# A change to a kernel

A Trainium2 kernel in Tile. Each change is traced through the code before it is run; then its result is given, and at the end why.

## The inputs

From the reference program:

~~~python
D_MODEL = 1024
BATCH = 1
SEQ = 256
DEPTH = 1
N_MEM = 256
SC_WIDTH = D_MODEL
SC_KERNEL = 3
CF_WIDTH = D_MODEL
CF_KERNEL = 31
XA_HEADS = 4
XA_HEAD_DIM = D_MODEL // XA_HEADS
PEER_HEADS = 8
PEER_NKEYS = 128
PEER_TOPK = 16
PEER_QDIM = 256
PEER_HALF = PEER_QDIM // 2
PEER_EXPERTS = PEER_NKEYS * PEER_NKEYS
PEER_CHUNK = 128
IN_COLS = 3 * SC_WIDTH + 2 * CF_WIDTH + 2 * D_MODEL
EPS = 1e-6
N_HEADS_A = 8
N_KV_A = 2
HEAD_DIM_A = 64
WINDOW = 128
BLOCK = 128
N_HEADS_B = 8
QK_NOPE = 64
QK_ROPE = 32
V_DIM_B = 64
Q_LORA = 256
KV_LORA = 128
ROPE_THETA = 10000.0
D_FF = 4 * D_MODEL
WIDTH_A = N_HEADS_A * HEAD_DIM_A
WIDTH_B = N_HEADS_B * V_DIM_B
KV_WIDTH_A = N_KV_A * HEAD_DIM_A
Q_HEAD_B = QK_NOPE + QK_ROPE
KV_HEAD_B = QK_NOPE + V_DIM_B
SPLITS = (D_MODEL, D_MODEL, WIDTH_A, KV_WIDTH_A, KV_WIDTH_A, Q_LORA, KV_LORA, QK_ROPE)
D_IN = int(sum(SPLITS))
SPLIT_IDX = tuple(int(i) for i in np.cumsum(SPLITS)[:-1])
_drawn_inputs = setup_inputs
def setup_inputs(seed=0):
    out = dict(first_inputs(seed))
    for name, value in second_inputs(seed + 1).items():
        if name != "x":
            out[name + "_2"] = value
    return out
def setup_inputs(seed=0):
    import zlib
    import numpy as np
    out = dict(_drawn_inputs(seed))
    spreads = {}
    factors = {'cf_b_pw1': 2.769,
     'cf_ln_g': 2.745,
     'cf_ln_b': 2.704,
     'norm_xa_g': 5.932,
     'norm_mem_g': 4.809,
     'q_a_norm_2': 7.439,
     'kv_a_norm_2': 4.657,
     'post_norm_mix_2': 3.743,
     'pre_norm_mlp_2': 12.825,
     'post_norm_mlp_2': 16.539,
     'sinks_2': 5.993}
    for name, (base, spread) in spreads.items():
        noise = np.random.default_rng([zlib.crc32(name.encode()), seed]).standard_normal(out[name].shape)
        drawn = base * np.exp(spread * noise) if base else spread * noise
        out[name] = __import__('jax').numpy.asarray(drawn.astype(out[name].dtype))
    for name, factor in factors.items():
        out[name] = (out[name] * factor).astype(out[name].dtype)
    return out
~~~

## The kernel

This version passes the check below. Parts that the changes do not touch are left out, as marked.

~~~python
from collections import deque
from contextlib import ExitStack
import numpy as np
import concourse.bass as bass
import concourse.tile as tile
from concourse import mybir
from concourse._compat import with_exitstack
import concourse._compat as _compat
def _quiet(msg, *args, **kwargs):
    kwargs.pop("level", None)
_compat.warn_once_per_call_stack = _quiet
_compat.log.warn_once_per_call_stack = _quiet
# ... lines 13 to 18 left out
OP = mybir.AluOpType
AX = mybir.AxisListType
PSUM = bass.MemoryType.PSUM
D = 1024
S = 256
KT = 8
EPS = 1e-6
# ... lines 26 to 37 left out
CC = {"ident": 0, "sel": 128, "mask": 256, "mdiag": 384, "iota": 640, "freq": 768, "sign": 769}
NCONST = 770
class Op:
    __slots__ = ("eng", "cost", "fn", "deps", "ev", "chain")
    def __init__(self, eng, cost, fn=None, deps=(), ev=None, chain=True):
        if fn is None:
            cost, fn = 0.0, cost
        self.eng, self.cost, self.fn, self.deps, self.ev, self.chain = eng, cost, fn, deps, ev, chain
# ... lines 46 to 50 left out
class Sched:
# ... lines 52 to 54 left out
        self.ev = {}
# ... lines 56 to 61 left out
    def est(self, co):
        op = co.op
        t = co.ready if op.chain else co.last
# ... lines 65 to 73 left out
        for eng, cost, bias in op.eng:
            st = max(t, self.vt[eng])
            if best is None or st + cost + bias < best[0]:
                best = (st + cost + bias, st, eng, cost)
        return best[1:]
    def emit(self, co, st, eng, cost):
# ... lines 80 to 84 left out
        self.vt[eng] = st + cost
        fin = st + cost + self.LAT
        if op.chain:
# ... lines 88 to 94 left out
    def pick(self, horizon):
        best = None
        for co in self.cos:
# ... lines 98 to 100 left out
            st, eng, cost = e
            if st >= horizon and not (eng == "pe" and st <= self.vt["pe"]):
                continue
            key = st + co.prio
            if best is None or key < best[0]:
                best = (key, co, st, eng, cost)
# ... lines 107 to 120 left out
        return max((self.ev[e] for e in evs), default=0.0)
# ... lines 122 to 140 left out
def c_dve(n, ap=0, fast=False):
    return 66 + n / (1.92 if fast else 0.96) + 60 * ap
def c_act(n, ap=0):
    return 93 + n / 1.2 + 93 * ap
# ... lines 145 to 149 left out
def tile_kernel(ctx, tc, A, out, dbg=None):
    nc = tc.nc
    V, ACT, POOL, PE, SP = nc.vector, nc.scalar, nc.gpsimd, nc.tensor, nc.sync
    ENG = {"dve": V, "pool": POOL, "act": ACT}
    sch = Sched()
    cpool = ctx.enter_context(tc.tile_pool(name="const", bufs=1))
# ... lines 156 to 165 left out
        mmlog.append(None)
        return mm.tile([128, 512], F32, tag="mm", name="mmb")
    def msb():
        return ms.tile([128, 512], F32, tag="ms", name="msb")
    def tt(o, a, b, op):
        return lambda e="dve": ENG[e].tensor_tensor(o, a, b, op=op)
    def act(o, a, f, **kw):
        return lambda e="act": ACT.activation(o, a, f, **kw)
    def either(n):
# ... lines 175 to 181 stand in the diff
    def vcol(name, j=0, w=1):
# ... lines 183 to 189 stand in the diff
    def keep_warm(n, deps):
        def f():
            wb = msb()
            for _ in range(n):
                PE.matmul(wb[:, 0:128], onesD, onesD, start=True, stop=True)
        sch.pe(214.0 * n, list(deps), f)
    units = []
    state = {"load": 0, "split": 0, "done": 0, "t": {}}
    def done(i):
# ... lines 199 to 201 left out
    def split_gen(u):
# ... lines 203 to 205 left out
        yield Op("act", c_act(1024), lambda: ACT.activation(h, w, AF.Copy), deps=u["wdep"], ev=("H", u["i"]))
        l = wpool.tile([128, 8, 128], FR, tag="wl", bufs=NL, name="wl")
        u["L"] = l
        yield Op((("pool", 2303.0, u.get("bias", -2000.0)), ("dve", c_dve(1024), 0.0)),
                 lambda e: ENG[e].tensor_tensor(l, w, h.bitcast(F32), op=OP.subtract), ev=("L", u["i"]))
    def split_halves(u):
# ... lines 212 to 215 left out
        for q in range(2):
            r = slice(4 * q, 4 * q + 4)
            yield Op("act", c_act(512), act(h[:, r], w[:, r], AF.Copy), deps=u["wdep"][q:] or u["wdep"], ev=("H", i, q))
        for q in range(2):
            r = slice(4 * q, 4 * q + 4)
            yield Op((("pool", c_pool(512), 0.0), ("dve", c_dve(512), 0.0)),
                     tt(l[:, r], w[:, r], h[:, r].bitcast(F32), OP.subtract), deps=[("H", i, q)], chain=False,
# ... lines 223 to 225 left out
    def ahead(i):
        while state["load"] < len(units) and state["load"] <= i + 3:
# ... lines 228 to 235 left out
            SP.dma_start(w, u["src"])
            st = max(sch.vt["sp"], sch.ev[lev(n - NW)] if n >= NW else 0.0)
            sch.vt["sp"] = st + 1400.0
            sch.ev[("W", n)] = st + 3400.0
# ... lines 240 to 251 left out
    def lin(u, mov, post, deps=(), M=128):
# ... lines 253 to 263 left out
    def blk(u, ks, deps, first, last, low=True, high=True):
        i, p = u["i"], u["p"]
        def f():
            n = 0
            todo = []
            for k in ks:
                xh, xl = u["mov"](k)
                if high:
                    todo += [(u["H"][:, k, :], xh), (u["H"][:, k, :], xl)]
            if low:
                for k in ks:
                    todo.append((u["L"][:, k, :], u["mov"](k)[0]))
            for a, b in todo:
                PE.matmul(p[:, :S], a, b, start=first and n == 0, stop=last and n == len(todo) - 1)
                n += 1
# ... lines 279 to 309 left out
        for k in range(nearly, 8):
            blk(u, [k], [kdeps(k)], False, k == 7)
            blk(v, [k], [kdeps(k)], False, k == 7)
        finish(u)
        finish(v)
    def sumsq_step(tmp_pool, acc, src, k, deps, ev, sq=None):
        if k == 0:
            yield Op("act", c_act(S), act(acc, src, AF.Square), deps=deps, ev=ev)
        else:
# ... lines 319 to 334 stand in the diff
    def hl_gain(H, L, src, g, n, hev, lev, deps=()):
        yield Op("act", c_act(n, 1), act(H, src, AF.Copy, scale=g), deps=deps, ev=hev)
        yield Op("dve", c_dve(n, 1),
# ... lines 338 to 344 stand in the diff
    x = P1.tile([128, 8, S], F32, name="x")
    mem = P1.tile([128, 8, S], F32, tag="m8", name="mem")
    e0 = [epool.tile([128, 8, S], FR, tag=t, name="e0" + t) for t in ("e0a", "e0b")]
    sqT = P1.tile([128, 8, S], F32, tag="gc", name="sqT")
    R0 = T1.tile([128, S], F32, tag="R", bufs=3, name="R0")
    def start():
        u = units[0]
        u["w"] = wpool.tile([128, 8, 128], F32, tag="w", bufs=NW, name="w")
        u["halves"], u["wdep"] = True, [("W", 0, 0), ("W", 0, 1)]
        SP.dma_start(x[:, 0:2], A["xT"][:, 0:2])
        SP.dma_start(u["w"][:, 0:4], u["src"][:, 0:4])
        SP.dma_start(u["w"][:, 4:8], u["src"][:, 4:8])
        for c in range(1, 4):
            SP.dma_start(x[:, 2 * c:2 * c + 2], A["xT"][:, 2 * c:2 * c + 2])
        for c in range(4):
            sch.ev["x", c] = 2900.0 + 750.0 * c + (1500.0 if c else 0.0)
        sch.ev["W", 0, 0], sch.ev["W", 0, 1] = 3650.0, 4400.0
        sch.vt["sp"] = 5200.0
        state["load"] = state["split"] = 1
        sch.spawn(split_halves(u), prio=-200.0, ready=0.0)
        keep_warm(NWARM, ())
        ACT.dma_start(vec[:, 24:], A["vec"][:, 24:])
        sch.spawn(warm(), ready=0.0)
        for k in range(8):
            sch.spawn(prep0(k), ready=3000.0, prio=10.0 * k)
        sch.spawn(stat0(), ready=3000.0, prio=60.0)
        sch.spawn(later(), ready=50000.0)
    def later():
        yield Op("act", c_act(128), act(identr, ident, AF.Copy))
        yield Op("dve", c_dve(8), tt(g12, vcol("final_g", 0, 8), vcol("pre_mix", 0, 8), OP.mult))
    def prep0(k):
        g = vcol("norm_mix_g", k)
        yield Op((("act", c_act(S, 1), 0.0), ("dve", c_dve(S, 1, True), 0.0)),
                 lambda e: act(e0[0][:, k], x[:, k], AF.Copy, scale=g)() if e == "act" else
# ... lines 379 to 381 left out
    def pair_sumsq(src, deps):
        acc = sqT[:, 0:2]
        for c in range(4):
            t = sqT[:, 2 * c:2 * c + 2]
            y = src[:, 2 * c:2 * c + 2]
            yield Op((("act", c_act(512), 0.0), ("pool", c_pool(512), 0.0)), lambda e, t=t, y=y:
                     ACT.activation(t, y, AF.Square) if e == "act" else POOL.tensor_tensor(t, y, y, op=OP.mult),
                     deps=deps(c), chain=False)
# ... lines 390 to 394 left out
        yield from rstd(sqT[:, 0], R0, (), "R0")
    memHL = P1.tile([128, 2, 8, S], FR, tag="mHL", name="memHL")
    Rm = T1.tile([128, S], F32, tag="R", bufs=3, name="Rm")
    def stat_mem():
        yield from pair_sumsq(mem, lambda c: ())
        yield from rstd(sqT[:, 0], Rm, (), "Rm")
    def prep_mem(k):
        t = T1.tile([128, S], F32, tag="mt", bufs=2, name="mt")
        yield Op(either(S), tt(t, mem[:, k], Rm, OP.mult), deps=["Rm"])
        yield from hl_gain(memHL[:, 0, k], memHL[:, 1, k], t, vcol("norm_mem_g", k), S, None, ("mem", k))
    def mem_part(c):
        if c == 4:
            SP.dma_start(cst, A["cst"])
            return
        SP.dma_start(mem[:, 2 * c:2 * c + 2], A["memT"][:, 2 * c:2 * c + 2])
        sch.vt["sp"] += 750.0
        if c < 3:
            return
        t = max(sch.vt["sp"], sch.vt["pe"]) + 3000.0
        sch.spawn(stat_mem(), ready=t, prio=400.0)
        def lane(ks):
            for k in ks:
                yield from prep_mem(k)
        for i in range(2):
            sch.spawn(lane(range(i, 8, 2)), ready=t, prio=400.0)
    def xg(k):
        return e0[0][:, k], e0[1][:, k]
    def mulR(p, R, dst, rdep, ev=None):
        return Op("dve", c_dve(S), tt(dst, p[:, :S], R, OP.mult), deps=[rdep], ev=ev)
    glu = P1.tile([128, 8, 30 + S], F32, name="glu")
    cc = P1.tile([128, 8, S], F32, name="cc")
    POOL.memset(glu[:, :, 0:30], 0.0)
# ... lines 427 to 438 left out
    def plain(p, dst, ev=None):
        return Op("act", c_act(S), act(dst, p[:, :S], AF.Copy), ev=ev)
# ... lines 441 to 446 left out
    def post_g(j):
        def g(p):
# ... lines 449 to 454 left out
            yield Op("act", c_act(S, 1), act(t, src, AF.Sigmoid, bias=vcol("b_pw1", 8 + j)))
# ... lines 456 to 469 left out
    def post_x(j):
        def g(p):
# ... lines 472 to 474 left out
            yield Op("pool", 40.0, lambda: POOL.memset(b[:, 0:2], 0.0))
# ... lines 476 to 491 left out
    def post_gate(key, j):
        def g(p):
            yield Op("act", c_act(S), act(gates[key][:, j], p[:, :S], AF.Sigmoid), ev=(key, j))
# ... lines 495 to 508 left out
    def layer_norm():
        acc = T1.tile([128, S], F32, tag="acc", name="accl")
        M0 = T1.tile([128, S], F32, tag="R", bufs=3, name="M0")
        Rl = T1.tile([128, S], F32, tag="R", bufs=3, name="Rl")
        ln["mu"], ln["R"] = M0, Rl
# ... lines 514 to 517 left out
        def f():
            b[0] = msb()
            PE.matmul(b[0][:, :S], onesD, acc, start=True, stop=True)
        yield Op("pe", 430.0, f)
        yield Op("act", c_act(S), lambda: ACT.activation(M0, b[0][:, :S], AF.Copy, scale=8.0 / 7.0), ev="M0")
        acc2 = T1.tile([128, S], F32, tag="acc", name="acc2")
        t7 = T1.tile([128, S], F32, tag="mt", bufs=2, name="t7")
        for j in range(8):
            t = t7 if j == 7 else T1.tile([128, S], F32, tag="cfa", bufs=3, name="cm")
            yield Op("dve" if j == 7 else either(S), *((c_dve(S),) if j == 7 else ()), tt(t, cc[:, j], M0, OP.subtract),
                     deps=[("cc", j)], chain=False, ev="t7" if j == 7 else None)
# ... lines 529 to 532 left out
        c = [None, None]
        def f1():
            c[0], c[1] = msb(), msb()
            PE.matmul(c[0][:, :S], onesD, t7, start=True, stop=True)
            PE.matmul(c[1][:, :S], onesD, acc2, start=True, stop=True)
        yield Op("pe", 860.0, f1)
        d2 = T1.tile([128, S], F32, tag="cfa", bufs=3, name="d2")
        yield Op("dve", c_dve(S), lambda: V.tensor_tensor(M0, M0, c[0][:, :S], op=OP.add), ev="mu")
        yield Op("act", c_act(S), lambda: ACT.activation(d2, c[0][:, :S], AF.Square), chain=False)
# ... lines 542 to 548 stand in the diff
        yield Op(either(S), lambda e="dve": ENG[e].tensor_tensor(cc[:, j], cc[:, j], ln["R"], op=OP.mult), deps=["Rl"])
        yield Op("act", c_act(S, 2), act(cc[:, j], cc[:, j], AF.Silu, scale=vcol("ln_g", j), bias=vcol("ln_b", j)))
        yield Op("act", c_act(S), act(cfHL[:, 0, j], cc[:, j], AF.Copy))
        yield Op("dve", c_dve(S), tt(cfHL[:, 1, j], cc[:, j], cfHL[:, 0, j].bitcast(F32), OP.subtract), ev=("cf", j))
    kHL = P1.tile([128, 2, 8, S], FR, name="kHL")
    vHL = P1.tile([128, 2, 2, D], FR, name="vHL")
    def mov_mem(k):
        return memHL[:, 0, k], memHL[:, 1, k]
    def post_k(n):
        def g(p):
            yield Op("act", c_act(S), act(kHL[:, 0, n], p[:, :S], AF.Copy))
# ... lines 560 to 562 left out
    def go_v(n):
        b = None
        for q in range(2):
# ... lines 566 to 573 left out
            def f(low):
                for m in range(2):
                    o = b[:, m * S:(m + 1) * S]
                    for k in range(4):
                        lh = memHL[:, 0, 4 * q + k, m * 128:(m + 1) * 128]
                        ll = memHL[:, 1, 4 * q + k, m * 128:(m + 1) * 128]
                        if not low:
                            PE.matmul(o, lh, wh[:, k], start=m == 0 and q == 0 and k == 0, stop=False,
                                      skip_group_check=True)
                            PE.matmul(o, ll, wh[:, k], start=False, stop=False, skip_group_check=True)
                        else:
                            PE.matmul(o, lh, wl[:, k], start=False, stop=q == 1 and k == 3, skip_group_check=True)
# ... lines 586 to 590 left out
    def post_v(n):
        def g(p):
# ... lines 593 to 595 left out
            yield Op("act", c_act(512), act(H, src, AF.Copy))
            yield Op("dve", c_dve(512), tt(L, src, H.bitcast(F32), OP.subtract), ev=("v", n))
        return g
    W = A
# ... lines 600 to 612 left out
    for i, (key, j) in enumerate(order2):
# ... lines 614 to 650 left out
    first = True
    sch.spawn(layer_norm(), prio=0.0)
    start()
    for key, j in order:
# ... lines 655 to 657 left out
        if first:
            go_k(u, lambda k: ("xg", k))
            first = False
        else:
            go(u)
    for i, (key, j) in enumerate(order2):
# ... lines 664 to 705 left out
    R1 = T1.tile([128, S], F32, tag="R", bufs=3, name="R1")
    def post_res(n, xt, H, L, gname, acc, ev, stat_ev, tmp, spill=None):
# ... lines 708 to 724 left out
    if dbg is not None and "x_mix" in dbg:
        sch.need([("s1", 7)])
        SP.dma_start(dbg["x_mix"], x)
# ... lines 728 to 736 left out
    def head_xa(h):
        b = {}
        def scores():
            p = b["s"] = msb()
            for t in range(2):
                n = 0
                for e in (2 * h, 2 * h + 1):
                    for a, c in ((0, 0), (0, 1), (1, 0)):
                        PE.matmul(p[:, t * S:(t + 1) * S], qHL[:, a, e, t * 128:(t + 1) * 128], kHL[:, c, e],
# ... lines 746 to 753 left out
        for t in range(2):
            yield Op("act", c_act(S, 2), lambda t=t: ACT.activation(
                pr[:, t], b["s"][:, t * S:(t + 1) * S], AF.Exp, scale=0.0625, bias=mx[:, 2 + t:3 + t],
                accum_out=mx[:, 4 + t:5 + t]))
        yield Op("dve", 80.0, lambda: V.reciprocal(mx[:, 6:8], mx[:, 4:6]))
# ... lines 759 to 761 left out
        def tr():
            p = b["t"] = msb()
            for m in range(2):
                for t in range(2):
                    PE.transpose(p[:, m * S + t * 128:m * S + (t + 1) * 128], pr[:, t, m * 128:(m + 1) * 128], ident)
        yield Op("pe", 4 * 215.0, tr)
        pT = pTs[:, h % 2]
        yield Op("act", c_act(512), lambda: ACT.activation(pT[:, 0], b["t"].rearrange("p (m t) -> p m t", m=2),
                                                           AF.Copy))
        yield Op("dve", c_dve(512), lambda: V.tensor_tensor(
            pT[:, 1], b["t"].rearrange("p (m t) -> p m t", m=2), pT[:, 0].bitcast(F32), op=OP.subtract))
        def ov():
            p = b["o"] = msb()
            for i in range(2):
                e = 2 * h + i
                n = 0
                for m in range(2):
                    for a, c in ((0, 0), (0, 1), (1, 0)):
                        PE.matmul(p[:, i * S:(i + 1) * S], vHL[:, a, m, e * 128:(e + 1) * 128], pT[:, c, m],
# ... lines 781 to 784 left out
        yield Op("act", c_act(512), lambda: ACT.activation(oA[:, 2 * h:2 * h + 2], src(), AF.Copy))
# ... lines 786 to 799 left out
    acc2 = cpool.tile([128, S], F32, name="accp")
    RpD = cpool.tile([128, 384], F32, name="RpD")
# ... lines 802 to 813 left out
    hT = cpool.tile([128, 2, S], F32, name="hT")
# ... lines 815 to 822 left out
    if dbg is not None and "p1" in dbg:
        SP.dma_start(dbg["p1"], x)
# ... lines 825 to 833 left out
    SP.dma_start(skF, A["subkeys"])
# ... lines 835 to 854 left out
    iota = cst[:, CC["iota"]:CC["iota"] + 128]
    def prep_sk():
        yield Op("act", c_act(256), act(skHL[:, 0], skF, AF.Copy))
# ... lines 858 to 860 left out
    def post_pq(n):
        h, q = divmod(n, 2)
        def g(p):
# ... lines 864 to 866 left out
            def f():
                if q == 0:
                    hb[h] = msb()
                b = hb[h]
                for t_ in range(2):
                    c0 = (t_ * 2 + q) * 128
                    for i, (a, c) in enumerate(((0, 0), (1, 0), (0, 1))):
                        PE.matmul(b[:, c0:c0 + 128], pqF[:, n, a, t_ * 128:(t_ + 1) * 128], skHL[:, c, q],
                                  start=i == 0, stop=i == 2)
            yield Op("pe", c_mm(128, 6), f, deps=["sk"])
            if q == 1:
                yield Op("act", c_act(512), lambda: ACT.activation(
                    scr[:, h * 512:(h + 1) * 512], hb[h], AF.Copy), ev=("sco", h))
        return g
    def top16(val, idx, src, tmp, n, ev=None, deps=()):
        yield Op("dve", c_dve(n), lambda: V.max(val[:, 0:8], src), deps=deps)
        yield Op("dve", c_dve(n), lambda: V.max_index(idx[:, 0:8], val[:, 0:8], src), chain=False)
        yield Op("dve", c_dve(n), lambda: V.match_replace(tmp, val[:, 0:8], src, LOW), chain=False)
        yield Op("dve", c_dve(n), lambda: V.max(val[:, 8:16], tmp))
        yield Op("dve", c_dve(n), lambda: V.max_index(idx[:, 8:16], val[:, 8:16], tmp), ev=ev)
    def topk_head(h):
        for t in range(2):
# ... lines 889 to 892 left out
            yield Op("dve", c_dve(256), lambda c=c, t=t: V.tensor_tensor(
                c.rearrange("p (a b) -> p a b", a=16), TS[:, t, h, 0][:, :, None].to_broadcast([128, 16, 16]),
                TS[:, t, h, 1][:, None, :].to_broadcast([128, 16, 16]), op=OP.add))
            yield from top16(FS[:, t, h], FP[:, t, h], c, cscr[t], 256, ev=("fin", h, t))
    def select(t):
        deps = [("fin", h, t) for h in range(8)]
        fs = FS[:, t]
        g3 = GF[:, t].rearrange("p (h r) -> p h r", h=8)
        yield Op("dve", c_dve(128), lambda: V.tensor_tensor(
            g3, fs, fs[:, :, 0:1].to_broadcast([128, 8, 16]), op=OP.subtract), deps=deps)
# ... lines 903 to 905 left out
        yield Op("dve", 130.0, lambda: V.reciprocal(sm, sm))
        yield Op("dve", c_dve(128), lambda: V.tensor_tensor(
            g3, g3, sm[:, :, None].to_broadcast([128, 8, 16]), op=OP.mult))
# ... lines 909 to 914 left out
        for q, (pos, dst) in enumerate(((AFi, IF), (BFi, JF))):
            for c in range(2):
                eq = EQ[c].rearrange("p (s r) -> p s r", r=16)
                eq4 = EQ[c].rearrange("p (h s r) -> p h s r", h=4, r=16)
                yield Op("dve", c_dve(1024), lambda eq=eq, pos=pos, c=c: V.tensor_tensor(
                    eq, pos[:, t, c * 64:(c + 1) * 64][:, :, None].to_broadcast([128, 64, 16]),
                    iota[:, None, 0:16].to_broadcast([128, 64, 16]), op=OP.is_equal))
                yield Op(either(1024), lambda e, eq4=eq4, c=c, q=q: ENG[e].tensor_tensor(
                    eq4, eq4, TIF[:, t, 4 * c:4 * c + 4, q][:, :, None, :].to_broadcast([128, 4, 16, 16]),
# ... lines 924 to 927 left out
        def f():
            b[0] = msb()
            for i, s in enumerate((IF, JF, GF)):
                PE.transpose(b[0][:, i * 128:(i + 1) * 128], s[:, t], ident)
        yield Op("pe", 3 * 215.0, f)
        cs = slice(t * 128, (t + 1) * 128)
        yield Op("act", c_act(128), lambda: ACT.activation(sel["i"][:, cs], b[0][:, 0:128], AF.Copy))
        yield Op("act", c_act(128), lambda: ACT.activation(sel["j"][:, cs], b[0][:, 128:256], AF.Copy))
        r = EQ[0][:, 0:128]
        yield Op("act", c_act(128), lambda: ACT.activation(sel[0][:, cs], b[0][:, 256:384], AF.Copy, scale=GS))
# ... lines 938 to 953 left out
    for i, key in enumerate(("i", "j", 0, 1)):
        sel[key] = sm_[:, i * S:(i + 1) * S]
    iotax = sm_[:, 5 * S:9 * S].rearrange("p (n t) -> p n t", t=8)
    def prep_iota():
        yield Op("dve", c_dve(1024), lambda: V.tensor_copy(iotax, iota[:, :, None].to_broadcast([128, 128, 8])),
# ... lines 959 to 969 left out
    def gbatch(hh, t0, pool):
# ... lines 971 to 976 left out
        bc = lambda v, n: v[:, None, sl].to_broadcast([128, n, 8])
# ... lines 978 to 985 left out
        def f():
            b[0] = pool()
            for t in range(8):
                for i in range(2):
                    PE.matmul(b[0][:, t * 64:(t + 1) * 64], ohJ[:, :, t], gI[i][:, :, t], start=i == 0, stop=i == 1)
# ... lines 991 to 1004 left out
    for n in range(128):
# ... lines 1006 to 1008 left out
        if n == 64:
            sch.need([("U", 62), ("sel", 0), ("sel", 1)])
            if dbg is not None and "scr" in dbg:
                SP.dma_start(dbg["scr"].rearrange("p a b -> p (a b)"), scr[:, 4608:6656])
# ... lines 1013 to 1018 left out
    if dbg is not None and "U1" in dbg:
        SP.dma_start(dbg["U1"], Ah[1][:, 40:48])
    sch.need([("Z", 0, t0) for t0 in range(0, 256, 8)])
    if dbg is not None and "Z0" in dbg:
        SP.dma_start(dbg["Z0"], Ah[0][:, 40:48])
# ... lines 1024 to 1031 left out
    def z_split(n):
        src = Ah[n // 64][:, n % 64]
        H, L = zs(n)
        deps = [("Z", n // 64, t0) for t0 in range(0, 256, 8)] if n >= 64 else ()
        yield Op("act", c_act(S), act(H, src, AF.Copy), deps=deps)
        yield Op("dve", c_dve(S), tt(L, src, H.bitcast(F32), OP.subtract), ev=("zz", n))
    def distances():
# ... lines 1039 to 1043 left out
        for i, (op, arg) in enumerate(((OP.arith_shift_right, 12), (OP.bitwise_and, 4095))):
# ... lines 1045 to 1056 left out
    def acc_unit(u, n, accs, opH, opL, deps, first, last):
        ahead(u["i"])
        sch.need([("H", u["i"])])
        def f(low):
            def h():
                for d in range(8):
                    o = accs[d // 2][:, (d % 2) * S:(d % 2 + 1) * S]
                    if not low:
                        PE.matmul(o, u["H"][:, d, :], opH, start=first and d % 2 == 0, stop=False,
                                  skip_group_check=True)
                        PE.matmul(o, u["H"][:, d, :], opL, start=False, stop=False, skip_group_check=True)
                    else:
                        PE.matmul(o, u["L"][:, d, :], opH, start=False, stop=last, skip_group_check=True)
            return h
# ... lines 1071 to 1076 left out
    pos_cols = bass.AP(tensor=A["pos"].tensor, offset=A["pos"].offset, ap=[[1, 128], [128, 2]])
    pos_rows = bass.AP(tensor=A["pos"].tensor, offset=A["pos"].offset, ap=[[0, 128], [1, S]])
# ... lines 1079 to 1088 left out
    def angles():
# ... lines 1090 to 1092 left out
        yield Op("dve", c_dve(S, 1), lambda: V.tensor_scalar(
            ang, ang, cst[:, CC["freq"]:CC["freq"] + 1], None, op0=OP.mult))
        for scale in (32768.0, 1.0):
            yield Op("dve", c_dve(S), lambda scale=scale: V.tensor_scalar(
                kk, ang, float(1.0 / (TWO_PI * scale)), None, op0=OP.mult))
            yield Op("dve", c_dve(S), lambda: V.tensor_scalar(kk, kk, MAGIC, None, op0=OP.add))
            yield Op("dve", c_dve(S), lambda: V.tensor_scalar(kk, kk, -MAGIC, None, op0=OP.add))
            for c in parts:
                yield Op("dve", c_dve(S), lambda c=c, scale=scale: V.scalar_tensor_tensor(
                    ang, kk, -c * scale, ang, op0=OP.mult, op1=OP.add))
# ... lines 1103 to 1107 left out
        yield Op("act", c_act(S, 1), act(sinT, ang, AF.Sin, scale=cst[:, CC["sign"]:CC["sign"] + 1]), ev="cos")
# ... lines 1109 to 1113 left out
    def acc_last(us, accs, ops, depsl, bank_done):
# ... lines 1115 to 1117 left out
        for b in range(4):
            def f(b=b):
                for u, (opH, opL) in zip(us, ops):
                    for d in (2 * b, 2 * b + 1):
                        o = accs[b][:, (d % 2) * S:(d % 2 + 1) * S]
                        for w, x in (("H", opH), ("H", opL), ("L", opH)):
                            PE.matmul(o, u[w][:, d, :], x, start=False, stop=u is us[-1] and w == "L",
                                      skip_group_check=True)
# ... lines 1126 to 1133 left out
    for n in range(128 - NLAST):
        if n in (8, 14, 20, 26):
            c = (n - 8) // 6
            SP.dma_start(xr[:, 2 * c:2 * c + 2], xd[:, 2 * c:2 * c + 2])
        if n == 72:
            angS[0] = epool.tile([128, 8, S], F32, tag="e0a", name="angS")
            SP.dma_start(angS[0][:, 0].bitcast(I32), pos_rows)
            SP.dma_start(angS[0][:, 4, 0:2].bitcast(I32), pos_cols)
# ... lines 1142 to 1166 left out
    def x1_squares(i):
        acc = (aS1, aS2)[i]
        for b in range(4):
            t = acc if b == 0 else T3.tile([128, 2, S], F32, tag="sg", bufs=3, name="sg")
            deps = [("x1", 2 * b), ("x1", 2 * b + 1)]
            if i == 0:
                yield Op("act", c_act(512), act(t, x1[:, 2 * b:2 * b + 2], AF.Square), deps=deps, chain=False)
            else:
                for q in range(2):
                    yield Op("act", c_act(S, 1), act(t[:, q], x1[:, 2 * b + q], AF.Square,
                                                     scale=vcol("final_g", 2 * b + q)), deps=deps, chain=False)
            if b:
                yield Op(either(512), tt(acc, acc, t, OP.add), ev=("aS", i, b))
    def x1_stats():
# ... lines 1181 to 1183 left out
        def f():
            b[0], b[1] = vacc[0], vacc[1]
            PE.matmul(b[0][:, :S], onesD, aS1[:, 0], start=True, stop=True)
            PE.matmul(b[1][:, :S], onesD, aS2[:, 0], start=True, stop=True)
        yield Op("pe", 860.0, f)
        yield Op("act", c_act(S), lambda: ACT.activation(RA, b[0][:, :S], AF.Identity, bias=epsc[:, 0:1]))
        yield Op("dve", c_dve(S), lambda: V.scalar_tensor_tensor(
            RR, RA, EPS, b[1][:, :S], op0=OP.mult, op1=OP.add))
        yield Op("act", 310.0, act(RR, RR, AF.Sqrt))
        yield Op("dve", 1670.0, lambda: V.reciprocal(RR, RR), ev="RR")
        yield Op("act", 310.0, act(RA, RA, AF.Sqrt))
        yield Op("dve", 1670.0, lambda: V.reciprocal(RA, RA), ev="RA")
# ... lines 1196 to 1205 left out
    if dbg is not None and "x1" in dbg:
        sch.need([("x1", 7)])
        SP.dma_start(dbg["x1"], x1)
    if dbg is not None and "xn" in dbg:
        sch.need([("xn", 7)])
        SP.dma_start(dbg["xn"], xn)
# ... lines 1212 to 1215 left out
    def setup3():
        yield Op("act", c_act(128), act(selr, cst[:, CC["sel"]:CC["sel"] + 128], AF.Copy))
        yield Op("act", c_act(128), act(mdr, cst[:, CC["mdiag"]:CC["mdiag"] + 128], AF.Copy), ev="mdr")
# ... lines 1219 to 1236 left out
    def clear():
        for t, ev in ((krM, "clr"), (kaM, "cla")):
            yield Op("pool", 1800.0, lambda t=t: POOL.memset(t.bitcast(F32), 0.0), ev=ev)
        for t, ev in zip(knM, ("cln0", "cln1")):
            for h in range(2):
                yield Op("pool", 900.0, lambda t=t, h=h: POOL.memset(t[:, 4 * h:4 * h + 4].bitcast(F32), 0.0),
# ... lines 1243 to 1248 left out
    def post_cq(i):
        def g(p):
# ... lines 1251 to 1254 left out
            if i == 1:
                yield from rstd(accq, Rq, [("sq", 1)], "Rq", scale=float(D // 256), bank=lambda: vacc[0])
# ... lines 1257 to 1259 left out
    def post_ckv(p):
# ... lines 1261 to 1264 left out
        yield from rstd(a, Rk, (), "Rk", scale=float(D // 128), bank=lambda: vacc[1])
        yield Op(either(S), tt(t, t, Rk, OP.mult))
        yield from hl_gain(ckHL[:, 0], ckHL[:, 1], t, vcol("kv_a_g"), S, None, "ckv")
    def post_kr(p):
# ... lines 1269 to 1271 left out
        yield Op(either(S), tt(t, t, csk, OP.mult), deps=["csk"])
        yield from hl(kk[:, 0], kk[:, 1], t, S, None, None)
        b = [None]
        def f():
            b[0] = vacc[2]
            for i in range(2):
                PE.matmul(b[0][:, :S], selr, kk[:, i], start=i == 0, stop=i == 1)
        yield Op("pe", c_mm(S, 2), f, deps=["mdr", ("qa", 0)])
        for q in range(4):
            r = slice(32 * q, 32 * q + 32)
            yield Op("act", c_act(S), lambda r=r, q=q: ACT.activation(krM[r, 0, q], b[0][r, :S], AF.Copy),
# ... lines 1283 to 1291 left out
    def post_ka(p):
        t = tmp3()
        yield mulR(p, RR, t, "RR")
        for q in range(2):
            r = slice(64 * q, 64 * q + 64)
            yield Op("act", c_act(S), lambda r=r, q=q: ACT.activation(kaM[r, 0, q], t[r], AF.Copy),
# ... lines 1298 to 1300 left out
    def post_va(p):
# ... lines 1302 to 1304 left out
        def f():
            b[0] = vacc[3]
            for i in range(2):
                PE.transpose(b[0][:, i * 128:(i + 1) * 128], t[:, i * 128:(i + 1) * 128], ident)
        yield Op("pe", 430.0, f, deps=[("qa", 1)])
        src = lambda: b[0][:, :S].rearrange("p (s c) -> p s c", s=2)
        yield Op("act", c_act(S), lambda: ACT.activation(vaP[:, 0], src(), AF.Copy))
# ... lines 1312 to 1331 left out
    def tail(lane, pev, free, scale):
# ... lines 1333 to 1338 left out
        yield Op("dve", 70.0, lambda: V.tensor_scalar(mx[:, 2:4], mx[:, 0:2], -scale, None, op0=OP.mult))
        for i in range(2):
            last = i == 1
            yield Op("act", c_act(256 - 128 * i, 2), lambda i=i: ACT.activation(
                pr[:, dst[i][0]:dst[i][1]], src[:, sl[i][0]:sl[i][1]], AF.Exp, scale=scale, bias=mx[:, 2 + i:3 + i],
                accum_out=mx[:, 4 + i:5 + i]), ev=("ex",) + pev if last else None)
        yield Op("dve", 80.0, lambda: V.reciprocal(mx[:, 6:8], mx[:, 4:6]))
# ... lines 1346 to 1349 left out
        def tr():
            for i, c in enumerate((257, 1, 129)):
                PE.transpose(b[:, i * 128:(i + 1) * 128], pr[:, c:c + 128], ident)
        yield Op("pe", 3 * 215.0, tr)
        yield Op("act", c_act(384), lambda: ACT.activation(pT[:, 0], b[:, 0:384], AF.Copy), deps=free)
        yield Op("dve", c_dve(384), lambda: V.tensor_tensor(
            pT[:, 1], b[:, 0:384], pT[:, 0].bitcast(F32), op=OP.subtract), ev=("pt",) + pev)
    def head_a(h, lane, pev, free):
        i, kv = h % 4, h // 4
        pr, b = prT[:, lane], LB[lane]
        yield Op("dve", c_dve(384), lambda: V.scalar_tensor_tensor(
            pr[:, 1:385], dist, -(2.0 ** -(h + 1)), cst[:, CC["mask"]:CC["mask"] + 384], op0=OP.mult, op1=OP.add))
        yield Op("dve", 70.0, lambda: V.tensor_copy(pr[:, 0:386:385], vcol("sinks", h).to_broadcast([128, 2])))
        def f():
            for t, o, w in ((1, 0, 256), (0, 256, 128)):
                for n, (a, c) in enumerate(((0, 0), (0, 1), (1, 0))):
                    PE.matmul(b[:, o:o + w], qaHL[:, a, i, t * 128:(t + 1) * 128], kaM[:, c, kv, 0:w],
                              start=n == 0, stop=n == 2)
        yield Op("pe", c_mm(S, 3) + c_mm(S, 3), f, deps=[("qa", i), "ka"] + (free if lane % 2 == 0 or pev[1] < 2 else []),
                 chain=False)
# ... lines 1370 to 1372 left out
    def head_b(h, lane, pev, free):
        b = LB[lane]
        def f():
            for t, o, w in ((1, 0, 256), (0, 256, 128)):
                tsl = slice(t * 128, (t + 1) * 128)
                for n, (a, c) in enumerate(((0, 0), (0, 1), (1, 0))):
                    PE.matmul(b[:, o:o + w], qnHL[:, a, h // 2, tsl], knM[c][:, h, 0:w], start=n == 0, stop=False,
                              skip_group_check=True)
                    PE.matmul(b[:, o:o + w], qrHL[:, a, h // 4, tsl], krM[:, c, h % 4, 0:w], start=False, stop=False,
                              skip_group_check=True)
                PE.matmul(b[:, o + w - 128:o + w], identr, mdr, start=False, stop=True, skip_group_check=True)
# ... lines 1384 to 1386 left out
    def attn(pairs, group, q):
        free = first_free[2 * group + q]
        for kind, i in pairs:
            h = (i, 4 + i)[q] if kind == "a" else 2 * i + q
            yield from (head_a if kind == "a" else head_b)(h, 2 * group + q, (kind, i, q), free)
            free = [("o" + kind, i)]
    first_free = (["Rq", ("qa", 0)], ["Rk", ("qa", 1)], ["kr"], ["va"])
    def outs(pairs, group):
        b = LB[2 * group]
        for kind, i in pairs:
            def f():
                for q in range(2):
                    pT = pTs[:, 2 * group + q]
                    n = 0
                    for s, (c0, c1), o0 in ((0, (0, 256), 0), (1, (256, 384), 128)):
                        for a, c in ((0, 0), (0, 1), (1, 0)):
                            v = vaP[:, a, s] if kind == "a" else vbP[:, a, s, i * 128:(i + 1) * 128]
                            PE.matmul(b[:, q * S + o0:(q + 1) * S], v, pT[:, c, c0:c1], start=n == 0, stop=n == 5,
                                      skip_group_check=True)
                            n += 1
            vd = ["va"] if kind == "a" else [("vb", 0), ("vb", 1), "kvb"]
            yield Op("pe", c_mm(S, 12), f, deps=[("pt", kind, i, 0), ("pt", kind, i, 1)] + vd)
            oHL = oaHL if kind == "a" else obHL[0]
            for q in range(2):
                r = slice(64 * q, 64 * q + 64)
                yield Op("act", c_act(S), lambda r=r, q=q: ACT.activation(
                    oHL[r, 0, i], b[r, q * S:(q + 1) * S], AF.Copy))
                yield Op("dve", c_dve(S), lambda r=r, q=q: V.tensor_tensor(
                    oHL[r, 1, i], b[r, q * S:(q + 1) * S], oHL[r, 0, i].bitcast(F32), op=OP.subtract),
                    ev=("o" + kind, i) if q == 1 else None)
# ... lines 1417 to 1422 left out
    def qb_tile(u, m, n):
        p = mmb()
        qbp[n] = p
        def f():
            i = 0
            for k in range(2):
                for w, c in (("H", 0), ("H", 1), ("L", 0)):
                    PE.matmul(p[:, :S], u[w][:, m * 2 + k, :], cqHL[:, c, k], start=i == 0, stop=i == 5)
                    i += 1
# ... lines 1432 to 1471 left out
    def post_kn(n, p):
        for q in range(2):
            r = slice(64 * q, 64 * q + 64)
            yield Op("act", c_act(S), lambda r=r, q=q: ACT.activation(knM[0][r, 2 * n + q], p[r, :S], AF.Copy),
# ... lines 1476 to 1479 left out
    def post_vb(s, p):
        yield Op("act", c_act(512), lambda: ACT.activation(vbP[:, 0, s], p, AF.Copy))
# ... lines 1482 to 1487 left out
    for n in range(4):
        p = mmb()
        def f(n=n, p=p):
            for i, (w, c) in enumerate((("H", 0), ("H", 1), ("L", 0))):
                PE.matmul(p[:, :S], u[w][:, n, :], ckHL[:, c], start=i == 0, stop=i == 2)
        sch.pe(c_mm(S, 3), [("H", u["i"]), ("L", u["i"]), "ckv"], f)
        mmlog[-1] = sch.spawn(post_kn(n, p), prio=-100.0, ready=sch.vt["pe"] + 150)
    for s in range(2):
        p = mmb()
        def f(s=s, p=p):
            for i, (w, c) in enumerate((("H", 0), ("H", 1), ("L", 0))):
                PE.matmul(p, ckHL[:, c, s * 128:(s + 1) * 128], u[w][:, 4:8, :], start=i == 0, stop=i == 2)
        sch.pe(c_mm(512, 3), [("H", u["i"]), ("L", u["i"]), "ckv"], f)
        mmlog[-1] = sch.spawn(post_vb(s, p), prio=-100.0, ready=sch.vt["pe"] + 150)
    done(u["i"])
# ... lines 1503 to 1509 stand in the diff
                yield Op("act", c_act(512), act(d, d, AF.Sigmoid), deps=[(key, "raw", j), (key, "raw", j + 1)],
                         chain=False, ev=(key, j // 2))
        yield from warm()
    sch.spawn(gate_sigmoid(), prio=0.0)
    go_gates(16 - len(gdone))
    sga, sgb = sg["ga"], sg["gb"]
    mgF = [epool.tile([128, 8, S], FR, tag=t, name="m" + t) for t in ("e0a", "e0b")]
    def go_o(u, n):
        begin(u)
        p = u["p"]
        for half, src, key in ((0, oaHL, "oa"), (1, obHL[0], "ob")):
            for k in range(4):
                def f(half=half, src=src, k=k):
                    o = p[:, half * S:(half + 1) * S]
                    PE.matmul(o, u["H"][:, half * 4 + k, :], src[:, 0, k], start=k == 0, stop=False)
                    PE.matmul(o, u["H"][:, half * 4 + k, :], src[:, 1, k], start=False, stop=False)
                    PE.matmul(o, u["L"][:, half * 4 + k, :], src[:, 0, k], start=False, stop=k == 3)
# ... lines 1527 to 1545 left out
    def post_out(n):
        def g(p):
            dst = accy[:, 0] if n == 0 else accy[:, 1] if n == 7 else T3.tile([128, S], F32, tag="sq", bufs=2, name="sq")
            yield Op("act", c_act(S), act(dst, p[:, :S], AF.Square), ev=("q3", n))
            yield Op("act", c_act(S, 1), act(yg[:, n], p[:, :S], AF.Copy, scale=vcol("post_mix", n)), ev=("yg", n))
# ... lines 1551 to 1563 left out
        yield Op(either(S), tt(y, y, R3, OP.mult), deps=["R3", ("yg", n)])
        yield Op(either(S), tt(xn[:, n], xn[:, n], y, OP.add), deps=[("xn", n)], ev=("x2", n))
        yield from hl_gain(eu[0][:, n], eu[1][:, n], xn[:, n], vcol("pre_mlp", n), S, None, ("x2g", n))
    def x2_squares():
        for c in range(4):
            t = acc4 if c == 0 else T3.tile([128, 2, S], F32, tag="sg", bufs=3, name="sg")
            yield Op("act", c_act(512), act(t, xn[:, 2 * c:2 * c + 2], AF.Square),
                     deps=[("x2", 2 * c), ("x2", 2 * c + 1)], chain=False)
# ... lines 1572 to 1599 left out
    def fin_bank(b):
# ... lines 1601 to 1604 left out
        for i, n in enumerate(ns):
            yield Op("act", c_act(S), act(dst[i], src[i], AF.Square), chain=False, ev=("q5", n))
        for i, n in enumerate(ns):
            if 0 < n < 7:
                yield Op((("dve", c_dve(S), 0.0), ("pool", c_pool(S), 300.0 if n > 4 else 0.0)),
                         tt(acc5[:, 0], acc5[:, 0], dst[i], OP.add), deps=[("q5", n), ("q5", 0)],
                         chain=False, ev=("s5", n))
        for i, n in enumerate(ns):
            yield Op((("act", c_act(S, 1), 0.0), ("dve", c_dve(S, 1), 0.0)), lambda e, i=i, n=n:
                     ACT.activation(yg[:, n], src[i], AF.Copy, scale=vcol("post_mlp", n)) if e == "act" else
                     V.tensor_scalar(yg[:, n], src[i], vcol("post_mlp", n), None, op0=OP.mult),
                     deps=[("q5", ns[1])], chain=False, ev=("yd", n))
    def fin():
        yield from rstd([acc5[:, 0], acc5[:, 1]], R5, [("s5", n) for n in range(1, 7)] + [("q5", 7)], "R5", bank=mmb)
        for n in range(0, 8, 2):
            r = R5[:, None, :].to_broadcast([128, 2, S])
            y, xx = yg[:, n:n + 2], xn[:, n:n + 2]
            eng = [("dve", c_dve(512), 0.0)] if n < 6 else [("pool", c_pool(512), 0.0)]
            yield Op(eng, tt(y, y, r, OP.mult), deps=["R5", ("yd", n), ("yd", n + 1)], chain=False)
            yield Op(eng, tt(y, y, xx, OP.add))
            yield Op("sp", 100.0, lambda n=n: SP.dma_start(out[:, n:n + 2], yg[:, n:n + 2]))
# ... lines 1626 to 1640 left out
def _layout(i):
# ... lines 1642 to 1668 left out
    a["cst"] = c
    a["w_in"] = _units(g["w_in"][0])
    kv = g["w_kv"][0]
    a["w_k"] = _units(kv[:, :D])
    a["w_v"] = np.ascontiguousarray(
        kv[:, D:].reshape(2, 4, 128, 4, 256).transpose(3, 0, 2, 1, 4).reshape(8, 128, 8, 128))
# ... lines 1675 to 1700 left out
def kernel(**inputs):
# ... lines 1702 to 1705 left out
    for name, a in _layout(inputs).items():
        arrays[f"in_{name}_dram"] = a
        aps[name] = nc.dram_tensor(f"in_{name}_dram", a.shape, mybir.dt.from_np(a.dtype), kind="ExternalInput").ap()
    o = nc.dram_tensor("out_0_dram", (128, 8, S), F32, kind="ExternalOutput").ap()
# ... lines 1710 to 1713 left out
    return np.ascontiguousarray(y.transpose(2, 1, 0).reshape(1, S, D))
~~~

## The check

Each version is built for the chip and then run in the instruction-level simulator with its race detector on. The run must end, and the outputs must be finite and agree with the reference within bounds. A version can fail by a data race, a semaphore race, a deadlock, NaN or inf, wrong values, a read of memory that it has not written, or a refusal by the build. The simulator fills memory that was never written with NaN and refuses most reads of bytes that still belong to an earlier tile. Tile gives a tile its slot at its first write; tiles of one tag take their slots in the order in which the code first writes them, while other ready work may be reordered; a deadlock over slots is found when the kernel is built.

## Change 1, to the kernel above

~~~diff
--- before.py
+++ after.py
@@ -175,7 +175,7 @@
         return (("dve", c_dve(n), 0.0), ("pool", c_pool(n), 0.0))
     vec = cpool.tile([128, NV], F32, name="vec")
     cst = cpool.tile([128, NCONST], F32, name="cst")
-    epsc = cpool.tile([128, 1], F32, name="epsc")
+    epsc = cpool.tile([128, 2], F32, name="epsc")
     onesD = cpool.tile([128, 128], F32, name="onesD")
     identr = cpool.tile([128, 128], FR, name="identr")
     g12 = cpool.tile([128, 8], F32, name="g12")
@@ -183,7 +183,8 @@
         return vec[:, VC[name] + j:VC[name] + j + w]
     ident = cst[:, 0:128]
     ACT.dma_start(vec[:, 0:24], A["vec"][:, 0:24])
-    POOL.memset(epsc, EPS)
+    POOL.memset(epsc[:, 0:1], EPS)
+    POOL.memset(epsc[:, 1:2], EPS / D ** 2)
     POOL.memset(onesD, 1.0 / D)
     NW, NH, NL = 3, 3, 3
     NWARM, NKEEP = 10, 0
@@ -319,16 +320,32 @@
             t = tmp_pool.tile([128, S], F32, tag="sq", bufs=2, name="sq")
             yield Op("act", c_act(S), act(t, src, AF.Square), deps=deps)
             yield Op(either(S), tt(acc, acc, t, OP.add), ev=ev)
+    def tokens(o, accs, first=True):
+        for t in range(2):
+            for i, a in enumerate(accs):
+                PE.matmul(o[:, t:t + 1], a[:, t * 128:(t + 1) * 128], onesD[:, 0:1],
+                          start=first and t == 0 and i == 0, stop=i == len(accs) - 1, skip_group_check=True)
+    def spread(R, st, bank, ev, n=2):
+        dg = cpool.tile([128, n, 128], F32, tag="dg", name="dg")
+        def f():
+            b = bank()
+            for i in range(n):
+                PE.matmul(b[:, i * 128:(i + 1) * 128], onesD, dg[:, i], start=i == 0, stop=True, skip_group_check=True)
+        yield Op("dve", 80.0, lambda: V.reciprocal(st, st))
+        yield Op("dve", c_dve(n * 128), lambda: V.tensor_tensor(
+            dg, ident[:, None, :].to_broadcast([128, n, 128]), st[:, :, None].to_broadcast([128, n, 128]), op=OP.mult))
+        yield Op("pe", 215.0 * n, f)
+        yield Op("act", c_act(n * 128), lambda: ACT.activation(R, bank()[:, :n * 128], AF.Copy), ev=ev)
     def rstd(acc, R, deps, ev, scale=1.0, bank=None):
         b = [None]
         accs = acc if isinstance(acc, (list, tuple)) else [acc]
+        st = cpool.tile([128, 2], F32, tag="st", bufs=4, name="st")
         def f():
             b[0] = (bank or msb)()
-            for i, a in enumerate(accs):
-                PE.matmul(b[0][:, :S], onesD, a, start=i == 0, stop=i == len(accs) - 1)
+            tokens(b[0][:, 256:258], accs)
         yield Op("pe", 430.0 * len(accs), f, deps=deps)
-        yield Op("act", 1700.0, lambda: ACT.activation(R, b[0][:, :S], AF.Sqrt, bias=epsc[:, 0:1], scale=scale))
-        yield Op("dve", 1670.0, lambda: V.reciprocal(R, R), ev=ev)
+        yield Op("act", 190.0, lambda: ACT.activation(st, b[0][:, 256:258], AF.Sqrt, bias=epsc[:, 1:2], scale=scale / D ** 2))
+        yield from spread(R, st, lambda: b[0], ev)
     def hl(H, L, src, n, hev, lev, src_psum=False):
         yield Op("act", c_act(n), act(H, src, AF.Copy), ev=hev)
         yield Op("dve", c_dve(n), lambda: V.tensor_tensor(L, src, H.bitcast(F32), op=OP.subtract), ev=lev)
@@ -338,7 +355,7 @@
                  lambda: V.scalar_tensor_tensor(L, src, g, H.bitcast(F32), op0=OP.mult, op1=OP.subtract), ev=lev)
     junk = cpool.tile([128, 1], F32, name="junk")
     def warm():
-        yield Op("act", 1380.0, lambda: ACT.activation(junk, epsc, AF.Sqrt))
+        yield Op("act", 1380.0, lambda: ACT.activation(junk, epsc[:, 0:1], AF.Sqrt))
     p1 = ExitStack()
     P1 = p1.enter_context(tc.tile_pool(name="p1", bufs=1))
     T1 = p1.enter_context(tc.tile_pool(name="t1", bufs=2))
@@ -542,7 +559,7 @@
         yield Op("dve", c_dve(S), lambda: V.tensor_tensor(d2, c[1][:, :S], d2, op=OP.subtract))
         yield Op("act", 310.0, lambda: ACT.activation(Rl, d2, AF.Sqrt, bias=epsc[:, 0:1]))
         yield Op("dve", 1670.0, lambda: V.reciprocal(Rl, Rl), ev="Rl")
-        yield Op("act", 1400.0, lambda: ACT.activation(junk, epsc, AF.Silu), chain=False)
+        yield Op("act", 1400.0, lambda: ACT.activation(junk, epsc[:, 0:1], AF.Silu), chain=False)
     def ln_tile(j):
         yield Op(either(S), lambda e="dve": ENG[e].tensor_tensor(cc[:, j], cc[:, j], ln["mu"], op=OP.subtract),
                  deps=["mu", "gates"])
@@ -1503,7 +1520,7 @@
     obHL[0] = P3a.tile([128, 2, 4, S], FR, tag="ob", name="obHL")
     sch.ev["kvb"] = sch.vt["pe"]
     def gate_sigmoid():
-        yield Op("act", 1400.0, lambda: ACT.activation(junk, epsc, AF.Sigmoid), deps=[("ex", kind, i, q) for kind in "ab" for i in range(4) for q in range(2)])
+        yield Op("act", 1400.0, lambda: ACT.activation(junk, epsc[:, 0:1], AF.Sigmoid), deps=[("ex", kind, i, q) for kind in "ab" for i in range(4) for q in range(2)])
         for j in range(0, 8, 2):
             for key in ("ga", "gb"):
                 d = sg[key][:, j:j + 2]
~~~

### Trace

1. The hunks, in order.
   - `epsc` grows to [128, 2]. Column 0 is EPS and column 1 is EPS / D². Both are Pool memsets.
   - `tokens` is new: N=1 matmuls into two PSUM columns.
   - `spread` is new: tag "dg", [128, n, 128] in `cpool`, bufs=1. It reads `st`, `ident` and `onesD`, and writes PSUM columns 0:256 and then `R`.
   - `rstd` gains tag "st" (bufs=4, [128, 2]). Its sums go to columns 256:258 of the bank.
   - Three dummy activations (in `warm`, `layer_norm` and `gate_sigmoid`) now read `epsc[:, 0:1]`.

2. `epsc`: both columns are memset before any generator runs. The other readers printed, in `layer_norm` and `x1_stats`, already use `epsc[:, 0:1]`, and `junk` is [128, 1], so the three dummy reads match in shape. Closed.

3. `tokens`: the stationary operand `a[:, t*128:(t+1)*128]` is [128, 128], and the moving operand `onesD[:, 0:1]` is [128, 1]. The output column therefore holds, on partition p, the mean over features of token t*128+p.
   - With one acc: t=0, i=0 has start=True and t=1, i=0 has start=False.
   - Does t=1 add onto old data? The Trainium skill's PSUM page says that a first matmul clears the written bits of the whole 2 KiB bank over the quadrants written. Column 257 is therefore clear and gets overwritten.
   - With two accs, as in `fin`: the order is (0,0) start, (0,1) adds, (1,0) overwrites, (1,1) adds. The values are right.

4. Bank use: `msb` and `mmb` tiles are 512 fp32 columns, so 256:258 is in range.
   - The calls with `vacc[0]` and `vacc[1]` formerly wrote only 0:256. Their start flag already cleared the whole bank's bits.
   - `spread` starts a new group in 0:256 only after `st` has been taken from 256:258 through the chain Sqrt, reciprocal, multiply, matmul. For i=1, start is False on clear bits, so it overwrites.
   - Everything is a tracked tile access, so the engine pairs on the bank are ordered. Closed.

5. Values: Sqrt gives sqrt(scale·mean/D² + EPS/D²) = sqrt(scale·mean + EPS)/D. The reciprocal gives D·r.
   - `dg[k, i, j]` = ident[k, j]·st[k, i], and `onesD` contributes 1/D, so R[p, i*128+j] = r for token i*128+j on every partition.
   - That is what the old line `ACT.activation(R, ..., AF.Sqrt` followed by a reciprocal produced. The algebra closes.

6. Legality: DVE multiplies two SBUF inputs, `ident` and `st`, both starting at partition 0. ACT reads PSUM. No GpSimd instruction touches PSUM. The added space is about 1 KiB for "dg" plus small "st" slots. Nothing is refused here.

7. Slots of "dg": with bufs=1, could two overlapping `rstd` chains (`post_cq` and `post_ckv`) lock? The second `dg` write waits for the first chain's matmuls, and those need only the first `dg`, which is already written, and `onesD`. PE in-order work placed between them could matter, but the deciding scheduler lines are left out. Nothing printed forms a cycle.

8. New reads: who writes `ident` before its first read? `ident = cst[:, 0:128]`, and the only printed write of `cst` is in `mem_part`: `if c == 4: SP.dma_start(cst, A["cst"])`. Before the change `rstd` read `onesD` and `epsc`, both memset at the top. Now every `rstd` reads `cst`.

9. First trip of `rstd`: `stat0` ends in `yield from rstd(sqT[:, 0], R0, (), "R0")` and is spawned in `start()` with `ready=3000.0`.
   - Its inputs are the four x pieces, whose events are 2900, 5150, 5900 and 6650.
   - Four squares of 512 columns and a few additions follow, so the modelled time of the `dg` multiply is on the order of 10 microseconds.
   - `start()` issues DMAs for x, for the halves of unit 0's weights and for `vec[:, 24:]`. It issues none for `cst`.

10. When is `cst` issued? `mem_part` takes c = 0..4. Calls 0 to 3 bring in `mem` and call 4 brings in `cst`, so `cst` comes after all of `mem`. The callers are in left-out lines.
    - The old first reader of `ident` is `later()`, spawned with `ready=50000.0`. That delay fits a constant block that arrives well into the first phase.
    - `mem` is context data for `w_k` and `w_v`, and `stat_mem` is scheduled behind the PE time then current, with prio 400.

11. Can `cst` nevertheless precede the first `dg`? The first units' results go through `mulR(p, R, dst, rdep, ...)`, which needs R0, and PSUM slots limit how many units may run before it. `ahead(0)` reaches only unit 3 (`state["load"] <= i + 3`), and `start()` has set load to 1. Five `mem_part` calls would have to fit among those first loads. The exact placement is not printed, but the early statistics point the other way.

12. What does the machine do in that order? The multiply is emitted with `cst` having no earlier writer, so there is no read-after-write edge and nothing delays it until the later DMA. It reads constants never written. A tile gets its slot at its first write, so the read concerns bytes that do not yet belong to `cst`. The later printed uses, `Rm`, `Rq`, `Rk` and `R5`, come after `cst` and would be sound.

13. Weighing: the arithmetic, the PSUM bits and the operands close. The fault met first is the `ident` read inside `stat0`'s `spread`, ahead of the only printed load of `cst`. It is fixed by emission order, not by chance timing. The doubt is the left-out call site of `mem_part`. The forecast is a read of memory not yet written, with NaN as its visible alternative.

Verdict before the run: it reads memory that it has not written, or goes out of bounds (chance of passing: 22 in 100).

### Result

The version read memory that it had not written, or went out of bounds.

~~~text
RuntimeError: Attempt to read data for sbuf tensor cst_75 (id: 7) accessed memory that's uninitialized
~~~

## Trying a fix

Steps 8 to 13 found this. The message's `cst_75` is the tile behind `ident`; `stat0` reaches `spread`'s `dg` multiply before the load in `mem_part(4)`. Columns 0:128 need a writer emitted in `start()`, before `stat0` is spawned; the later load keeps only columns from 128.

~~~diff
--- before.py
+++ after.py
@@ -382,4 +382,5 @@
         keep_warm(NWARM, ())
         ACT.dma_start(vec[:, 24:], A["vec"][:, 24:])
+        ACT.dma_start(cst[:, 0:128], A["cst"][:, 0:128])
         sch.spawn(warm(), ready=0.0)
         for k in range(8):
@@ -422,5 +423,5 @@
     def mem_part(c):
         if c == 4:
-            SP.dma_start(cst, A["cst"])
+            SP.dma_start(cst[:, 128:], A["cst"][:, 128:])
             return
         SP.dma_start(mem[:, 2 * c:2 * c + 2], A["memT"][:, 2 * c:2 * c + 2])
~~~

The identity's DMA is emitted before every `spread`, so Tile makes the multiply wait for it. The two loads cover disjoint columns and all 770 together, and they need no new space. What remains is what the first stop may have hidden: the numerical bounds of the new reciprocal path. The operand and bank checks in steps 3 to 6 hold, so passing is likelier than not. Chance of passing: 83 in 100.

The patched version passed the check.

The pass confirms that a load of columns 0:128 issued in `start()` gives the multiply its producer. The patch cures the fault and keeps all of change 1; it gives up only the single load of `cst`. The narrowed load was not tested alone. That `stat0` is the reader rests on left-out scheduler lines, since the message names no reader. The single "dg" slot and the bounds held; the patched version was not run on a chip.

## Why change 1 failed

The deciding rule, that unwritten memory may as a rule not be read, comes from the stated check and the message. A read traced before any write of its bytes has nothing to be ordered after.

In the passing kernel the only constant tiles `rstd` read were `onesD` and `epsc`, both memset at the top, and the first printed user of `ident`, `later()`, waited with `ready=50000.0`.

A chip would be harmed: by the code, with no dependency the multiply takes whatever bytes SBUF holds as the identity, so the tile that this `rstd` fills, likely R0, would be wrong (not run).

The trace in hindsight. The forecast was right. Steps 8 to 10 decided it. Step 12's claim that `Rm` comes after `cst` is unsupported: `stat_mem` is spawned in `mem_part` at c = 3, one call before the load of `cst` at c = 4, though its `ready` time may still put it later. The early load in `start()` covers that reader as well. Steps 10 and 11 rested on the left-out callers of `mem_part`; the result settles that a read came before the load. Step 7's doubt about "dg" slots with bufs=1 is answered by the patched version, which passes with that tag unchanged. Which `rstd` read first is not shown, so `stat0` remains likely.

To carry over. When a change makes a shared helper read a constant tile, find the write of the bytes read and check that it is traced before the helper's first read of them, since a read traced before any write has no producer to wait for.
